# A change to a kernel

A Trainium2 kernel in raw Bass. Each change is traced through the code before it is run; then its result is given, and at the end why.

## The inputs

From the reference program:

~~~python
D_MODEL = 1024
BATCH = 1
SEQ = 512
DEPTH = 1
EPS = 1e-6
MLA_HEADS = 8
MLA_Q_LORA = 256
MLA_KV_LORA = 256
MLA_NOPE = 64
MLA_ROPE = 32
MLA_V = 64
MLA_QK = MLA_NOPE + MLA_ROPE
MLA_W = MLA_HEADS * MLA_V
ROPE_THETA = 10000.0
Q_BLOCK = 128
DN_HEADS = 8
DN_DK = 64
DN_DV = 64
DN_KW = DN_HEADS * DN_DK
DN_VW = DN_HEADS * DN_DV
DN_CONV = 5
DN_CHUNK = 64
MEM_TOKENS = 256
MEM_HEADS = 4
MEM_HD = 128
MEM_W = MEM_HEADS * MEM_HD
N_BRANCH = 3
D_FF = -(-8 * D_MODEL // (3 * 256)) * 256
IN_SIZES = (MLA_Q_LORA, MLA_KV_LORA, MLA_ROPE,
            DN_KW, DN_KW, DN_VW, DN_VW,
            2 * DN_HEADS, 2 * DN_HEADS,
            MEM_W,
            N_BRANCH * D_MODEL)
IN_COLS = sum(IN_SIZES)
kernel_name = "hybrid_mla_gdn_mem_encoder"
_drawn_inputs = setup_inputs
def setup_inputs(seed: int = 0) -> dict:
    key = jax.random.key(seed)
    ks = iter(jax.random.split(key, 40))
    f32 = jnp.float32
    nrm = lambda shape, fan_in: jax.random.normal(next(ks), shape, f32) * (fan_in ** -0.5)
    gain = lambda shape: 1.0 + 0.02 * jax.random.normal(next(ks), shape, f32)
    L = DEPTH
    x = jax.random.normal(next(ks), (BATCH, SEQ, D_MODEL), f32)
    mem = jax.random.normal(next(ks), (BATCH, MEM_TOKENS, D_MODEL), f32)
    positions = (jnp.arange(SEQ, dtype=jnp.int32)[None, :]
                 + jax.random.randint(next(ks), (BATCH, 1), 0, 4096, dtype=jnp.int32))
    a_log = jnp.log(jax.random.uniform(next(ks), (L, 2, DN_HEADS), f32, 1.0, 16.0))
    dt = jnp.exp(jax.random.uniform(next(ks), (L, 2, DN_HEADS), f32,
                                    float(np.log(1e-3)), float(np.log(1e-1))))
    dt_bias = dt + jnp.log(-jnp.expm1(-dt))
    return {
        "x": x,
        "mem": mem,
        "positions": positions,
        "norm_mix": gain((L, D_MODEL)),
        "w_in": nrm((L, D_MODEL, IN_COLS), D_MODEL),
        "mla_q_norm": gain((L, MLA_Q_LORA)),
        "mla_w_uq": nrm((L, MLA_Q_LORA, MLA_HEADS * MLA_QK), MLA_Q_LORA),
        "mla_kv_norm": gain((L, MLA_KV_LORA)),
        "mla_w_ukv": nrm((L, MLA_KV_LORA, MLA_HEADS * (MLA_NOPE + MLA_V)), MLA_KV_LORA),
        "dn_conv": nrm((L, DN_CONV, 2 * DN_KW + DN_VW), DN_CONV),
        "dn_a_log": a_log,
        "dn_dt_bias": dt_bias,
        "dn_out_norm": gain((L, DN_DV)),
        "mem_norm": gain((L, D_MODEL)),
        "mem_w_kv": nrm((L, D_MODEL, 2 * MEM_W), D_MODEL),
        "w_branch_mla": nrm((L, MLA_W, D_MODEL), MLA_W),
        "w_branch_dn": nrm((L, DN_VW, D_MODEL), DN_VW),
        "w_branch_mem": nrm((L, MEM_W, D_MODEL), MEM_W),
        "w_out": nrm((L, D_MODEL, D_MODEL), D_MODEL),
        "norm_ffn": gain((L, D_MODEL)),
        "ffn_w_gate_up": nrm((L, D_MODEL, 2 * D_FF), D_MODEL),
        "ffn_w_down": nrm((L, D_FF, D_MODEL), D_FF),
        "final_norm": gain((D_MODEL,)),
    }
def setup_inputs(seed=0):
    import zlib
    import numpy as np
    out = dict(_drawn_inputs(seed))
    spreads = {}
    factors = {'norm_mix': 4.131,
     'mla_q_norm': 21.451,
     'mla_kv_norm': 23.465,
     'dn_out_norm': 24.93,
     'mem_norm': 29.369,
     'norm_ffn': 13.97,
     'final_norm': 22.575}
    for name, (base, spread) in spreads.items():
        noise = np.random.default_rng([zlib.crc32(name.encode()), seed]).standard_normal(out[name].shape)
        drawn = base * np.exp(spread * noise) if base else spread * noise
        out[name] = __import__('jax').numpy.asarray(drawn.astype(out[name].dtype))
    for name, factor in factors.items():
        out[name] = (out[name] * factor).astype(out[name].dtype)
    return out
~~~

## The kernel

This version passes the check below. Parts that the changes do not touch are left out, as marked.

~~~python
from contextlib import ExitStack
import concourse.bass as bass
from concourse import mybir
import numpy as np
F32 = mybir.dt.float32
F32R = mybir.dt.float32r
BF16 = mybir.dt.bfloat16
I32 = mybir.dt.int32
ALU = mybir.AluOpType
ACT = mybir.ActivationFunctionType
AX = mybir.AxisListType
P = 128
SEQ, D = 512, 1024
NT, KD = SEQ // P, D // P
MEM = 256
NM = MEM // P
EPS = 1e-6
H, NOPE, ROPE, DV = 8, 64, 32, 64
QK = NOPE + ROPE
# ... lines 20 to 26 left out
NP = NF // 2
GU_ORDER = [i + NP * u for i in range(NP) for u in range(2)]
STEPS = 2 * NP
# ... lines 30 to 70 left out
def weight_blocks(w_in, w_uq, w_ukv, w_mem, w_br, w_out, w_gu):
# ... lines 72 to 82 left out
    for i, (k0, k) in enumerate(MV_PARTS):
# ... lines 84 to 88 left out
    for c in range(4):
        for b in range(3):
            out.append((("gate", c, b), [rows(w_in, C_GATE + b * D + 256 * c, 256)], KD, 256))
# ... lines 92 to 99 left out
def psum_uses():
# ... lines 101 to 128 left out
    for m in range(NM):
# ... lines 130 to 140 left out
    def heads(which, t):
        for g in range(2):
            turn((which, t, g), high)
# ... lines 144 to 174 left out
    for n in range(NT * H):
# ... lines 176 to 179 left out
        elif n < VALUES0:
# ... lines 181 to 183 left out
            elif i == 2:
# ... lines 185 to 188 left out
        last = g - 1
# ... lines 190 to 240 left out
    for n, f in enumerate(GU_ORDER):
        use(("g", f), (2 * n + 4) % 8)
        use(("u", f), (2 * n + 5) % 8)
    for group in (FIRST_FOUR, LAST_THREE):
        for i, m in enumerate(group):
# ... lines 246 to 248 left out
def hybrid_encoder_kernel(nc, tables, x, mem, positions, norm_mix, w_in, mla_q_norm, mla_w_uq, mla_kv_norm,
# ... lines 250 to 255 left out
    index = {b[0]: n for n, b in enumerate(blocks)}
# ... lines 257 to 260 left out
    RAW = 3
    ctx = ExitStack()
    with ctx:
# ... lines 264 to 273 left out
        KB = 1024
# ... lines 275 to 300 left out
        rstd = put("rstd", [P, 64])
# ... lines 302 to 325 left out
        x_tok = v("x_tok", [P, NT, D], 56)
        square = v("square", [P, D], 48)
# ... lines 328 to 340 left out
        mem_tok = v("mem_tok", [P, NM, D], 96)
        mkT = v("mkT", [P, MH, MEM], 96)
        mv_tok = v("mv_tok", [P, NM, 512], 100)
# ... lines 344 to 365 left out
        LT = [in_ring(f"LT{i}", [P, 2, 4, P], kb) for i, kb in enumerate((32, 36, 16, 0))]
# ... lines 367 to 378 left out
        w_sum = nc.dram_tensor("w_sum", (D_FF, D), F32, kind="Internal").ap()
# ... lines 380 to 389 left out
        x1 = v("x1", [P, NT, D], 90)
        square3 = v("square3", [P, D], 72)
        acts = v("acts", [P, NP, 7, 256], 0)
        sums_at = [(v0 + 77 * KB), hbase + 12 * KB, hbase + 20 * KB]
        a_hi = [at(f"a_hi{i}", [P, 4, 256], F32R, o) for i, o in enumerate(sums_at)]
        a_lo = [at(f"a_lo{i}", [P, 4, 256], F32R, o + 4 * KB) for i, o in enumerate(sums_at)]
        dw = [at(f"dw{i}", [P, 4, 512], F32, ring + 8 * KB * ((len(blocks) + i) % RAW)) for i in range(RAW)]
# ... lines 397 to 401 left out
        def sem(name):
            return ctx.enter_context(nc.semaphore(name))
# ... lines 404 to 410 left out
        vec_landed = sem("vec_landed")
        vec2_landed = sem("vec2_landed")
        first_landed = sem("first_landed")
# ... lines 414 to 420 stand in the diff
        fin_landed = sem("fin_landed")
        out_stored = sem("out_stored")
        consts_ready = sem("consts_ready")
# ... lines 424 to 429 left out
        xs_ready = sem("xs_ready")
# ... lines 431 to 491 left out
        dw_hi, dw_lo, step_used = sem("dw_hi"), sem("dw_lo"), sem("step_used")
# ... lines 493 to 515 left out
        def consumed(eng, n):
            kind, *i = blocks[n][0]
            last = {"dn": lambda: ("dn", 2 * i[0] + 1), "c": lambda: ("c", i[0], NT - 1), "mq": lambda: ("mq", 2 * i[0] + 1),
                    "mkv": lambda: ("mk", 2 * i[0] + 1) if i[0] < 2 else ("mv", NM - 1) if i[0] == 1 + len(MV_PARTS) else None,
# ... lines 520 to 537 left out
        def f32(ap):
            return ap.bitcast(F32)
# ... lines 540 to 544 left out
        def step_free(eng, s):
            if s < 2:
                filled(eng, ("u", GU_ORDER[NF - 2 + s]))
            elif s - 2 == NP - 1:
                filled(eng, ("M", FIRST_FOUR[-1], 1))
# ... lines 550 to 555 stand in the diff
            return t * 16 + d * 8
        VEC_ROWS = [(norm_mix[0], V_MIX, 8), (mem_norm[0], V_MEM, 8), (norm_ffn[0], V_FFN, 8),
                    (mla_q_norm[0], V_Q, 2), (mla_kv_norm[0], V_KV, 2)]
        ROOTS_BEFORE = {"x": 0, "mem": 2, "c": 3, "qk": 4, "o": 5, "ffn": 6, "final": 7}
        block = ctx.enter_context(nc.Block())
        @block.sync
        def _(sp):
            xt = x[0].rearrange("(t p) d -> t p d", p=P)
            for t in range(NT):
                sp.dma_start(x_tok[:, t, :], xt[t]).then_inc(x_landed[t], 16)
            def move_blocks():
                for g in range(NT):
                    sp.wait_ge(lt_ready, 2 * g + 2)
                    square_of = LT[g][:, :, :, :].rearrange("p u j n -> p (u j) n")
                    for k in range(P // BLOCK):
                        b = slice(BLOCK * k, BLOCK * k + BLOCK)
# ... lines 572 to 591 left out
            for n, (name, sources, k, width) in enumerate(blocks):
# ... lines 593 to 611 left out
                dst = w_raw[n % RAW][:, 0:k * width].rearrange("p (k n) -> p k n", k=k)
                if n == 0:
                    sp.dma_start(dst[:, 0:k // 2, :], sources[0][:, 0:k // 2, :]).then_inc(first_landed, 16)
                    sp.dma_start(dst[:, k // 2:k, :], sources[0][:, k // 2:k, :]).then_inc(w_landed[0], 32)
                    continue
                for s in sources:
                    c = s.shape[2]
                    sp.dma_start(dst[:, :, at_col:at_col + c], s).then_inc(w_landed[n % RAW], 32 // len(sources))
                    at_col += c
            upper, lower = (slice(0, D_FF // 2), slice(D_FF // 2, D_FF))
            left, right = slice(0, 512), slice(512, D)
# ... lines 623 to 626 left out
            for s in range(STEPS):
                if s < RAW:
                    sp.wait_ge(w_lo_done, NB - RAW + 1 + s)
                else:
                    sp.wait_ge(dw_lo, s - RAW + 1)
                i, slot, landed = s % NP, dw[s % 3], dw_landed[s % 3]
# ... lines 633 to 649 left out
        def _(pool):
# ... lines 651 to 655 left out
            half = slice(KD // 2 * 256, KD * 256)
            pool.wait_ge(w_hi_done, 1)
            pool.tensor_tensor(w_lo[0][:, half], w_raw[0][:, half], f32(w_hi[0][:, half]), ALU.subtract).then_inc(w_lo_done, 1)
# ... lines 659 to 671 left out
            def link(ins):
                link_n[0] += 1
                ins.then_inc(pool_done, 1)
                pool.wait_ge(pool_done, link_n[0])
            def rotate(xh, n, cb, sb, scratch, done, count, to=None):
# ... lines 677 to 680 left out
                for dst, half, table in ((t[0], lo_, cb), (t[1], hi_, sb), (t[2], lo_, sb)):
                    link_n[0] += 1
                    pool.tensor_tensor(dst, half, table, ALU.mult).then_inc(pool_done, 1)
                link(pool.tensor_tensor(t[3], hi_, cb, ALU.mult))
                link(pool.tensor_tensor(to[:, :, 0:w], t[0], t[1], ALU.subtract))
# ... lines 686 to 688 left out
            pool.tensor_tensor(c7_lo[:, :], c7_raw[:, :], f32(c7_hi[:, :]), ALU.subtract).then_inc(c7_split, 1)
# ... lines 690 to 701 left out
            for t in range(NT):
                kv_ = k_tok[:, t, :].rearrange("p (h n) -> p h n", n=DK)
                pool.tensor_tensor(kv_, kv_, heads(rstd[:, 32 + t * 8:32 + t * 8 + 8]), ALU.mult).then_inc(tok_ready, 1)
# ... lines 705 to 824 left out
            def copy_part(n):
                r = slice(D_FF // COPIES * n, D_FF // COPIES * (n + 1))
                pool.dma_start(w_sum[r, :], ffn_w_down[0][r, :]).then_inc(sum_begun, 16)
            def quarter_sum(n):
                part, which = divmod(n, 4)
                size = D_FF // 2 // (SUM_PARTS // 4)
                top = slice(size * part, size * (part + 1))
                low = slice(D_FF // 2 + top.start, D_FF // 2 + top.stop)
                left, right = slice(0, 512), slice(512, D)
                dst_r, dst_c, src_r, src_c = ((low, left, top, left), (low, right, low, left), (top, left, top, right),
                                              (top, right, low, right))[which]
# ... lines 836 to 844 left out
            def pair_sums(i):
# ... lines 846 to 848 left out
                pool.tensor_tensor(a(4), a(0), a(3), ALU.subtract).then_inc(act_sums, 1)
                pool.tensor_tensor(a(5), a(1), a(0), ALU.subtract).then_inc(act_sums, 1)
                pool.tensor_tensor(a(6), a(1), a(3), ALU.subtract).then_inc(act_sums, 1)
                pool.wait_ge(act_sums, 5 * i + 3)
                pool.tensor_tensor(a(1), a(2), a(3), ALU.subtract).then_inc(act_sums, 1)
                pool.wait_ge(act_sums, 5 * i + 4)
                pool.tensor_tensor(a(2), a(2), a(0), ALU.subtract).then_inc(act_sums, 1)
            for i in range(NP):
# ... lines 857 to 860 left out
                if i == NP - 1:
                    pool.wait_ge(dw_lo, 3)
                pair_sums(i)
# ... lines 864 to 869 stand in the diff
                pool.tensor_tensor(y_out[t][:, c], x1[:, t, c], fin_w[:, c], ALU.mult).then_inc(xw_ready, 1)
        @block.tensor
        def _(pe):
# ... lines 873 to 878 left out
            def by_feature(key, wname, c0, a_hi, a_lo, n=SEQ, k_n=KD, source=None, m=P):
                claim(pe, key)
                o, c1 = bank(key, m, n), c0 + m
                wh, wl = hi(wname), lo(wname)
                for k in range(k_n):
# ... lines 884 to 887 left out
                    last = product(o, wh[:, k, c0:c1], wl[:, k, c0:c1], a_hi[:, k, 0:n], a_lo[:, k, 0:n],
                                   k == 0, k == k_n - 1)
                last.then_inc(full(key), 1)
            def by_token(key, wname, c0, c1, a_hi, a_lo, t, k_n=KD, k0=0):
                claim(pe, key)
                o = bank(key, P, c1 - c0)
                wh, wl = hi(wname), lo(wname)
                for k in range(k_n):
                    m = product(o, a_hi[:, k0 + k, t * P:(t + 1) * P], a_lo[:, k0 + k, t * P:(t + 1) * P],
                                wh[:, k, c0:c1], wl[:, k, c0:c1], k == 0, k == k_n - 1)
# ... lines 898 to 901 left out
            pe.wait_ge(idle_ready, 1)
            idle_products(6)
            pe.wait_ge(vec_landed, 16 * 2)
# ... lines 905 to 920 stand in the diff
                else:
                    need(("dn", i))
                for j in range(2):
# ... lines 924 to 929 left out
            def latent(cb, t):
                key, tok, cols = ("c", cb, t), slice(t * P, (t + 1) * P), slice(CW * cb, CW * cb + CW)
                claim(pe, key)
                o = bank(key, P, CW)
                wh, wl = hi(("c", cb)), lo(("c", cb))
                for k in range(KD - 1):
                    product(o, hT_hi[:, k, tok], hT_lo[:, k, tok], wh[:, k, :], wl[:, k, :], k == 0, False)
                pe.wait_ge(c7_split, 1)
                product(o, hT_hi[:, KD - 1, tok], hT_lo[:, KD - 1, tok], c7_hi[:, cols], c7_lo[:, cols], False,
                        True).then_inc(full(key), 1)
            for cb in range(2):
                need(("c", cb))
                for t in range(NT):
                    latent(cb, t)
                pe.wait_ge(xs_ready, NT + NM)
                for k in range(4 * cb, 4 * cb + 4):
                    claim(pe, ("memT", k))
                    for t in range(NM):
                        m = pe.transpose(bank(("memT", k))[:, t * P:(t + 1) * P], mem_tok[:, t, k * P:(k + 1) * P], ident[:, :])
                    m.then_inc(full(("memT", k)), 1)
            for i in range(2):
                need(("mq", i))
                for j in range(2):
                    by_feature(("mq", 2 * i + j), ("mq", i), j * P, hT_hi, hT_lo)
            pe.wait_ge(xs_ready, 2 * NT + NM)
            for k in range(4):
                claim(pe, ("cT", k))
                for t in range(NT):
                    m = pe.transpose(bank(("cT", k))[:, t * P:(t + 1) * P], c_tok[:, t, 32 + k * P:32 + (k + 1) * P], ident[:, :])
                m.then_inc(full(("cT", k)), 1)
            for i in range(2):
# ... lines 961 to 977 left out
            def memory_values(n):
                if n == -1:
                    for i, (k0, kn) in enumerate(MV_PARTS):
                        name = ("mkv", 2 + i)
                        need(name)
                        wh, wl = hi(name), lo(name)
                        for j in range(NM):
                            key, tok = ("mv", j), slice(j * P, (j + 1) * P)
                            if i == 0:
                                claim(pe, key)
                            for k in range(kn):
                                m = product(bank(key), memT_hi[:, k0 + k, tok], memT_lo[:, k0 + k, tok], wh[:, k, :], wl[:, k, :],
# ... lines 990 to 994 left out
            def attention(name, nh, nk, q_of, k_of, v_of, width, beside=lambda n: None):
# ... lines 996 to 1010 left out
                def values(n):
                    t, h = divmod(n, nh)
                    key = (name, "O", t)
                    if n == 0:
                        for j in range(NM):
# ... lines 1016 to 1046 left out
            turn_out = attention("mem", MH, NM, lambda h: mqT[:, h, :], lambda h: mkT[:, h, :],
# ... lines 1048 to 1057 left out
            def head_T(which, t, ready):
                pe.wait_ge(ready, t + 1)
                for g in range(2):
                    key = (which, t, g)
# ... lines 1062 to 1119 left out
            def decay(kind, g, p):
                for d, key in ((0, ("Df", kind, g, p)), (1, ("Db", kind, g, p))):
                    pe.wait_ge(rows_ready, 2 + d)
                    claim(pe, key)
                    q = slice(32 * tile_of(g, d), 32 * tile_of(g, d) + 32)
                    pe.matmul(bank(key), lhs_rows[q, d, :], rhs_rows[q, d, p, :, :].rearrange("p j n -> p (j n)"), start=True,
                              stop=True).then_inc(full(key), 1)
            def pairs(kind, g, d):
# ... lines 1128 to 1132 left out
                for j in range(4):
                    for p in range(2):
                        key = (kind, g, d, p)
                        half = slice(64 * p, 64 * p + 64)
# ... lines 1137 to 1141 left out
            def beside_attention(n):
# ... lines 1143 to 1146 left out
                elif PREP0 <= n < VALUES0:
# ... lines 1148 to 1150 left out
                    elif i == 2:
# ... lines 1152 to 1273 left out
            def scan_queries(g):
                for d in range(2):
                    t = tile_of(g, d)
                    key = ("QS", g, d)
                    claim(pe, key)
                    for j in range(4):
                        m = pe.matmul(bank(key)[:, j * P:(j + 1) * P], dnT[:, j, t * P:(t + 1) * P], state[:, d, j, :],
                                      start=True, stop=True)
                    m.then_inc(full(key), 1)
# ... lines 1283 to 1324 left out
            for g in range(NT):
# ... lines 1326 to 1329 left out
                for s in range(FIRST, LEVELS):
# ... lines 1331 to 1342 left out
                        pairs("A", g, 0)
                        if g + 1 < NT:
                            first_inverse(g + 1)
# ... lines 1346 to 1359 stand in the diff
            scan_values(NT - 1)
            z_tile(1)
            scan_outputs(NT - 1)
# ... lines 1363 to 1383 left out
            def turn_x1(t, ks):
                released(pe, ("wo", ks[0] // 4, t))
                for k in ks:
# ... lines 1387 to 1392 left out
            for half in range(2):
                for kk in range(2):
# ... lines 1395 to 1397 left out
                    wh, wl = hi(("wo", half, kk)), lo(("wo", half, kk))
                    for t in range(NT):
# ... lines 1400 to 1402 left out
                        for k in range(4):
                            kg = 4 * kk + k
                            m = product(bank(key), mT_hi[:, kg, t * P:(t + 1) * P], mT_lo[:, kg, t * P:(t + 1) * P],
                                        wh[:, k, :], wl[:, k, :], kg == 0, kg == KD - 1)
# ... lines 1407 to 1416 left out
            def part_feature(key, f, c0, ks):
                if ks[0] == 0:
                    claim(pe, key)
                wh, wl = hi(("gu", f)), lo(("gu", f))
                for k in ks:
                    released(pe, ("h2T", k))
                    last = product(bank(key), wh[:, k, c0:c0 + P], wl[:, k, c0:c0 + P], hT_hi[:, k, :], hT_lo[:, k, :],
                                   k == 0, k == KD - 1)
                if ks[-1] == KD - 1:
                    last.then_inc(full(key), 1)
            def spread_rstd():
# ... lines 1428 to 1430 left out
                for t in range(NT):
                    m = pe.matmul(bank(key)[:, t * P:(t + 1) * P], rstd[:, t:t + 1].broadcast_to([P, P]), ident[:, :],
# ... lines 1433 to 1445 left out
            def down_product(s, m, a_unit, w_unit, tiles=(0, 1)):
                wh, wl, ah, al = step_in(s)
                c = slice(512 * w_unit, 512 * w_unit + 512)
                first, last = s % NP == 0, s % NP == NP - 1
                for t in tiles:
# ... lines 1451 to 1453 left out
                    r = slice(t * P, (t + 1) * P)
                    ins = product(bank(key), ah[:, a_unit, r], al[:, a_unit, r], wh[:, c], wl[:, c], first, last)
# ... lines 1456 to 1458 left out
            def step_ready(s):
                pe.wait_ge(dw_lo, s + 1)
                pe.wait_ge(a_lo_done, s + 1)
            for s in range(STEPS - 2):
# ... lines 1463 to 1465 left out
                if s != NP - 1:
                    ins.then_inc(step_used, 1)
            for m, a_unit, w_unit in ((3, 0, 2), (2, 1, 0)):
# ... lines 1469 to 1474 stand in the diff
                    down_product(s, 6, 2, 1, (t,))
        @block.scalar
        def _(act):
            link_n = [0]
            def link(ins):
                link_n[0] += 1
                ins.then_inc(act_done, 1)
                act.wait_ge(act_done, link_n[0])
            def A(o, i, f=ACT.Copy, **kw):
                return nc.scalar.activation(o, i, f, **kw)
# ... lines 1485 to 1497 left out
            def squares(src, scratch, dst, scale=1.0):
# ... lines 1499 to 1501 left out
                A(scratch, src, ACT.Square, scale=scale, accum_out=dst).then_inc(ssq_ready, 1)
            def root(which, out_, in_, t=0):
                act.wait_ge(ms_ready, ROOTS_BEFORE[which] + t + 1)
# ... lines 1505 to 1509 left out
            def split_T(key, dst, vec, cols=SEQ):
                filled(act, key)
                A(dst, bank(key, P, cols), scale=vcol[:, vec:vec + 1]).then_inc(split_hi, 1)
# ... lines 1513 to 1517 left out
            for t in range(NT):
                act.wait_ge(x_landed[t], 16)
                squares(x_tok[:, t, :], square[:, :], small[:, 0, t:t + 1])
# ... lines 1521 to 1524 left out
                if t % 2 == 1:
                    root("x", small[:, 2, t - 1:t + 1], small[:, 1, t - 1:t + 1], t // 2)
            def first_weights(k0, landed, target, done):
                act.wait_ge(landed, target)
                c = slice(k0 * 256, (k0 + KD // 2) * 256)
# ... lines 1530 to 1536 stand in the diff
                split_T(("hT", k), hT_hi[:, k, :], V_MIX + k)
            prep(("dn", 1))
            filled(act, ("vec2",))
            A(vcol[:, V_MEM:NV], bank(("vec2",), P, NV)[:, V_MEM:NV]).then_inc(free(("vec2",)), 1)
            released(act, ("vec2",))
            for i in range(6):
# ... lines 1543 to 1547 left out
                for j in range(2):
# ... lines 1549 to 1551 left out
                    A(dnT[:, ct, :], bank(("dn", ct)), scale=vcol[:, c:c + 1]).then_inc(conv_first, 1)
# ... lines 1553 to 1558 left out
            root("mem", small[:, 2, 32:32 + NM], small[:, 1, 32:32 + NM])
# ... lines 1560 to 1580 left out
            root("c", small[:, 2, 0:2 * NT], small[:, 1, 0:2 * NT])
# ... lines 1582 to 1584 left out
            link(A(dg[:, 4, :], dg[:, 4, :], ACT.Exp, scale=-1.0))
            link(A(dg[:, 4, :], dg[:, 4, :], ACT.Ln, bias=1.0))
            link(A(alog[:, :], alog[:, :], ACT.Exp))
            A(dg[:, 3, :], dg[:, 1, :], ACT.Exp, scale=-1.0).then_inc(dg_e, 1)
# ... lines 1589 to 1598 left out
            for i in range(2):
                prep(after(("mkv", i)))
                for j in range(2):
                    key = ("mk", 2 * i + j)
                    filled(act, key)
                    A(mkT[:, 2 * i + j, :], bank(key, P, 256), scale=MHD ** -0.5).then_inc(free(key), 1)
            prep(("mkv", 3))
            def memory_values(n):
                if n == 1:
                    prep(("mkv", 4))
                    prep(("uq", 0))
                    for j in range(NM):
# ... lines 1611 to 1613 left out
            def attention(name, nh, nk, base_n, dst, beside=lambda n: None):
                cols = nk * P
                for n in range(NT * nh):
# ... lines 1617 to 1626 left out
                    if h == 3 and t > 0:
                        out_T(name, t - 1, dst)
                    beside(n)
            def out_T(name, t, dst):
                key = (name, "oT", t)
                filled(act, key)
                ins = A(dst[:, :, t * P:(t + 1) * P], bank(key).rearrange("p (k n) -> p k n", k=4))
# ... lines 1634 to 1639 left out
            attention("mem", MH, NM, 0, oT_mem, memory_values)
            prep(("ukv", 0))
            out_T("mem", NT - 1, oT_mem)
            def heads_T(which, dst, t, ready):
                for g in range(2):
                    key = (which, t, g)
                    filled(act, key)
                    ins = A(dst[:, 4 * g:4 * g + 4, t * P:(t + 1) * P], bank(key, QK).rearrange("p (h n) -> p h n", h=4))
                    ins.then_inc(free(key), 1)
            for t in range(NT):
                if t >= 2:
                    filled(act, ("qT", t - 2, 1))
                for key, c0, c1 in ((("uqA", t), 0, 512), (("uqB", t), 512, 768)):
                    filled(act, key)
                    ins = A(qk_tok[:, t % 2, c0:c1], bank(key, P, c1 - c0), scale=QK ** -0.5)
# ... lines 1655 to 1666 left out
            root("qk", small[:, 2, :], small[:, 1, :])
            act.wait_ge(sq_ready, 2 * NT)
            for t in range(NT):
                for i, nm in enumerate(("kvA", "kvB")):
# ... lines 1671 to 1699 left out
            def gap(kind, g, p):
# ... lines 1701 to 1704 left out
                A(dec[:, p, :, :], bank(key).rearrange("p (h n) -> p h n", h=4), ACT.Relu, scale=-1.0).then_inc(free(key), 1)
# ... lines 1706 to 1708 left out
            def beside_attention(n):
# ... lines 1710 to 1713 left out
                elif PREP0 <= m < VALUES0:
# ... lines 1715 to 1719 left out
                    elif i == 2:
# ... lines 1721 to 1806 left out
            root("o", small[:, 2, 0:32], small[:, 1, 0:32])
# ... lines 1808 to 1835 left out
            def ffn_squares(half, t):
                released(act, ("wo", half, t))
                squares(x1[:, t, 512 * half:512 * half + 512], square3[:, 512 * half:512 * half + 512],
                        small[:, 0, NT * half + t:NT * half + t + 1], D ** -0.5)
# ... lines 1840 to 1851 left out
            prep(("gu", GU_ORDER[1]))
            root("ffn", small[:, 2, 0:NT], small[:, 1, 0:NT])
            filled(act, ("rbc",))
# ... lines 1855 to 1866 stand in the diff
                    n, first = factors(s), 3 if s < NP else 0
                    act.wait_ge(act_sums, 5 * (s % NP + 1))
                    A(ah[:, 0:n, :], acts[:, s % NP, first:first + n, :]).then_inc(a_hi_done, 1)
            for n, f in enumerate(GU_ORDER):
# ... lines 1871 to 1885 left out
            def final_squares(n):
                half, t = FINAL[n]
                act.wait_ge(x2_ready, n + 1)
                squares(x1[:, t, 512 * half:512 * half + 512], square4[:, 512 * half:512 * half + 512],
                        small[:, 0, NT * half + t:NT * half + t + 1], D ** -0.5)
            for s in range(1, STEPS):
# ... lines 1892 to 1906 left out
            root("final", small[:, 2, 0:2], small[:, 1, 0:2], 0)
# ... lines 1908 to 1911 left out
            for t in range(2):
                A(y_out[t], y_out[t], scale=rstd[:, 32 + t:33 + t]).then_inc(y_ready[t], 1)
            for n in (6, 7):
                final_squares(n)
            root("final", small[:, 2, 2:4], small[:, 1, 2:4], 1)
            act.wait_ge(rstd_final, 2)
            act.wait_ge(xw_ready, 6)
            for t in (2, 3):
                A(y_out[t][:, 0:512], y_out[t][:, 0:512], scale=rstd[:, 32 + t:33 + t]).then_inc(y_ready[t], 1)
        @block.vector
        def _(dve):
            link_n = [0]
            def link(ins):
                link_n[0] += 1
                ins.then_inc(dve_done, 1)
                dve.wait_ge(dve_done, link_n[0])
            def tt(o, a, b, op):
                return dve.tensor_tensor(o, a, b, op)
            def prep(name):
# ... lines 1931 to 1935 left out
                tt(w_lo[n % 2][:, 0:size], w_raw[n % RAW][:, 0:size], f32(w_hi[n % 2][:, 0:size]),
                   ALU.subtract).then_inc(w_lo_done, 1)
# ... lines 1938 to 1944 left out
            def rsqrt(which, cols, width, dst, t=0, done=None, begun=False):
                if not begun:
                    mean_squares(cols, width)
# ... lines 1948 to 1959 stand in the diff
                    link(ins)
            def split_T(n, key, dst_hi, dst_lo, vec, cols=SEQ):
                dve.wait_ge(split_hi, n + 1)
                ins = dve.scalar_tensor_tensor(out=dst_lo, in0=bank(key, P, cols), scalar=vcol[:, vec:vec + 1],
# ... lines 1964 to 1981 stand in the diff
            tt(w_lo[0][:, half], w_raw[0][:, half], f32(w_hi[0][:, half]), ALU.subtract).then_inc(first_lo, 1)
            for k in range(KD):
                split_T(k, ("hT", k), hT_hi[:, k, :], hT_lo[:, k, :], V_MIX + k)
            dve.wait_ge(w_lo_done, 1)
            prep(("dn", 1))
            for i in range(6):
# ... lines 1988 to 1992 left out
                if i == 5:
                    dve.wait_ge(ssq_ready, NT + NM)
                    dve.tensor_scalar(small[:, 1, 32:32 + NM], small[:, 0, 32:32 + NM], 1.0 / D, EPS, ALU.mult,
# ... lines 1996 to 2027 left out
            root_of("mem", slice(32, 32 + NM), rstd[:, 32:32 + NM])
            for t in range(NM):
                dve.tensor_scalar(mem_tok[:, t, :], mem_tok[:, t, :], rstd[:, 32 + t:33 + t], None,
                                  ALU.mult).then_inc(xs_ready, 1)
# ... lines 2032 to 2039 left out
            root_of("c", slice(0, 2 * NT), rstd[:, 0:2 * NT])
            dve.wait_ge(c_copied, 2 * NT)
            for t in range(NT):
                dve.tensor_scalar(c_tok[:, t, 32:CW], c_tok[:, t, 32:CW], rstd[:, t:t + 1], None, ALU.mult)
                dve.tensor_scalar(c_tok[:, t, CW:2 * CW - 32], c_tok[:, t, CW:2 * CW - 32], rstd[:, NT + t:NT + t + 1], None,
                                  ALU.mult).then_inc(xs_ready, 1)
# ... lines 2046 to 2070 left out
                    dve.tensor_reduce(smax[:, n % 4:n % 4 + 1], bank((name, "S", n), P, cols), AX.X, ALU.max,
                                      negate=True).then_inc(max_ready, 1)
# ... lines 2073 to 2113 left out
            tt(dg[:, 5, :], dg[:, 1, :], dg[:, 0, :], ALU.subtract).then_inc(gc_ready, 1)
# ... lines 2115 to 2118 left out
            attention("mem", MH, NM, 0, query_weights)
# ... lines 2120 to 2128 left out
            mean_squares(slice(0, 64), 1.0)
# ... lines 2130 to 2135 left out
            for d in range(2):
                dve.tensor_copy(rowq[:, d, :, 0:8], gc_top[:, d])
                tt(rowq[:, d, :, 8:16], gc_all[:, d], gc_top[:, d], ALU.subtract)
                dve.tensor_scalar(rowq[:, d, :, 16:24], gc_top[:, d], -1.0, None, ALU.mult)
                link(tt(rowq[:, d, :, 24:32], gc_top[:, d], gc_all[:, d], ALU.subtract))
            dve.wait_ge(nb_ready, 1)
            tt(neg_bexp[:, :], neg_beta[:, :], dg[:, 4, :], ALU.mult).then_inc(rowq_ready, 1)
            rsqrt("qk", slice(0, 64), 1.0, rstd[:, :], begun=True)
            dve.tensor_scalar(rstd[:, 0:32], rstd[:, 0:32], DK ** -0.5, None, ALU.mult).then_inc(rstd_dn, 1)
            dve.wait_ge(kr_roped, 1)
            for t in range(NT):
# ... lines 2147 to 2150 left out
                dst = qk_tok[:, t % 2, :].rearrange("p (h n) -> p h n", n=QK)
                for i, nm in enumerate(("kvA", "kvB")):
                    key = (nm, t)
                    dve.wait_ge(k_copied, 2 * t + i + 1)
                    dve.tensor_copy(dst[:, 4 * i:4 * i + 4, 0:NOPE],
                                    bank(key).rearrange("p (h n) -> p h n", n=128)[:, :, 0:NOPE]).then_inc(free(key), 1)
                kr = krot[:, t:t + 1, :].broadcast_to([P, H, ROPE])
                dve.tensor_copy(dst[:, :, NOPE:QK], kr).then_inc(k_placed, 1)
# ... lines 2159 to 2179 left out
            def gap(kind, g, p):
# ... lines 2181 to 2183 left out
                dve.scalar_tensor_tensor(out=dec[:, p, :, :], in0=quad(key), scalar=0.0, in1=dec[:, p, :, :], op0=ALU.min,
                                         op1=ALU.subtract).then_inc(free(key), 1)
# ... lines 2186 to 2195 left out
            def beside_attention(n):
# ... lines 2197 to 2199 left out
                elif n < 2:
                    rows_spread(n)
                elif PREP0 <= m < VALUES0:
                    g, i = divmod(m - PREP0, 5)
                    for p in range(2):
                        if i == p:
                            gap("L", g, p)
                        elif i == 3:
                            upper(g, p)
                        elif i == 4:
# ... lines 2210 to 2303 left out
            def scan_queries(g):
                for d in range(2):
                    t = tile_of(g, d)
                    key, c = ("QS", g, d), col(t, d)
                    filled(dve, key)
                    out_ = o_tok[:, t, :] if g == 1 else scaled[d][:, :]
                    ins = tt(out_.rearrange("p (h n) -> p h n", n=DV), bank(key).rearrange("p (h n) -> p h n", n=DV),
                             heads(dg[:, 4, c:c + 8]), ALU.mult)
                    if g > 1:
                        link(ins)
                        released(dve, ("O", NT - 1 - g, 1 - d))
                        ins = tt(o_tok[:, t, :], o_tok[:, t, :], scaled[d][:, :], ALU.add)
                    ins.then_inc(free(key), 1)
# ... lines 2317 to 2323 left out
            def scan_update(g):
                for d in range(2):
# ... lines 2326 to 2329 left out
                    for p in range(2):
                        h = slice(64 * p, 64 * p + 64)
                        src, dst = quad(key)[h, :, h], state[h, d, :, h]
                        if g == 0:
                            ins = dve.tensor_copy(dst, src)
                        else:
                            ins = tt(dst, src, state_g[h, d, :, h], ALU.add)
# ... lines 2337 to 2339 left out
            for g in range(NT):
# ... lines 2341 to 2345 left out
                for s in range(FIRST, LEVELS):
# ... lines 2347 to 2359 left out
                    if s == 5:
                        gap("A", g, 1)
                        if last > 0:
                            scan_queries(last)
# ... lines 2364 to 2376 left out
            scan_queries(NT - 1)
# ... lines 2378 to 2387 left out
            link(tt(small[:, 3, 0:32], rstd[:, 0:32], rstd[:, 0:32], ALU.mult))
            link(tt(small[:, 0, 0:32], small[:, 0, 0:32], small[:, 3, 0:32], ALU.mult))
            rsqrt("o", slice(0, 32), DV, rstd[:, 32:64])
            link(tt(rstd[:, 32:64], rstd[:, 32:64], rstd[:, 0:32], ALU.mult))
            for t in range(NT):
                ov = o_tok[:, t, :].rearrange("p (h n) -> p h n", n=DV)
                tt(ov, ov, heads(rstd[:, 32 + t * 8:32 + t * 8 + 8]), ALU.mult).then_inc(o_norm, 1)
            prep(("gate", 0, 1))
            for b, src in ((0, oT_mla), (2, oT_mem)):
                dve.wait_ge(osplit_hi, 1 + b // 2)
                tt(oT_lo[:, b, :, :], src[:, :, :], f32(oT_hi[:, b, :, :]), ALU.subtract).then_inc(osplit_lo, 1)
# ... lines 2399 to 2408 left out
            tt(oT_lo[:, 1, :, :], oT_dn[:, :, :], f32(oT_hi[:, 1, :, :]), ALU.subtract).then_inc(osplit_lo, 1)
            for c in range(4):
# ... lines 2411 to 2435 left out
                for j in range(2):
                    dve.wait_ge(merge_hi, 2 * c + j + 1)
                    tt(mT_lo[:, 2 * c + j, :], part[:, j, :], f32(mT_hi[:, 2 * c + j, :]), ALU.subtract).then_inc(merge_lo, 1)
# ... lines 2439 to 2455 left out
            dve.wait_ge(ssq_ready, 3 * NT + NM)
# ... lines 2457 to 2461 left out
            root_of("ffn", slice(0, NT), rstd[:, 0:NT], 0, rstd_ffn)
            dve.wait_ge(rstd_ffn, 1)
            minus = rstd[:, 8:8 + NT]
            link(dve.tensor_scalar(minus, rstd[:, 0:NT], -1.0, None, ALU.mult))
            released(dve, ("rbc",))
            def step_difference(s):
                if s < NP:
                    step_landed(dve, s)
                    d = dw[s % 3]
                    tt(d[:, 0, :], d[:, 0, :], d[:, 3, :], ALU.subtract).then_inc(dw_diff, 1)
            def acts_rest(s):
                _, _, ah, al = step_in(s)
                n, first = factors(s), 3 if s < NP else 0
                dve.wait_ge(a_hi_done, s + 1)
# ... lines 2476 to 2485 stand in the diff
                if n == NF - 1:
                    step_difference(0)
                    step_difference(1)
# ... lines 2489 to 2496 left out
                dst = acts[:, f % NP, 0:4, :].rearrange("p (a u) b -> p u a b", u=2)[:, f // NP]
                tt(dst, in_two(gate_act[:, n % 2, :]), in_two(bank(key)), ALU.mult).then_inc(free(key), 1)
            def add_to(row, half, t, src, sign=1):
                tile = 2 * row + t
                c = x1[:, tile, 512 * half:512 * half + 512]
                scale = (rstd if sign > 0 else minus)[:, tile:tile + 1]
                return dve.scalar_tensor_tensor(out=c, in0=src, scalar=scale, in1=c, op0=ALU.mult, op1=ALU.add)
            def take(m, t, *places):
                key = ("M", m, t)
                filled(dve, key)
                for n, (row, half, sign) in enumerate(places):
# ... lines 2508 to 2518 left out
            def final_means(b):
                dve.wait_ge(ssq_ready, 3 * NT + NM + 4 * b + 4)
                dve.scalar_tensor_tensor(out=small[:, 1, 2 * b:2 * b + 2], in0=small[:, 0, 2 * b:2 * b + 2], scalar=EPS,
                                         in1=small[:, 0, NT + 2 * b:NT + 2 * b + 2], op0=ALU.add, op1=ALU.add).then_inc(ms_ready, 1)
            for s in range(1, STEPS):
# ... lines 2524 to 2557 left out
            root_of("final", slice(0, 2), rstd[:, 32:34], 0, rstd_final)
# ... lines 2559 to 2565 left out
            root_of("final", slice(2, 4), rstd[:, 34:36], 1, rstd_final)
            dve.wait_ge(rstd_final, 2)
            dve.wait_ge(fin_landed, 16)
            for t in (2, 3):
                dve.scalar_tensor_tensor(out=y_out[t][:, 512:D], in0=x1[:, t, 512:D], scalar=rstd[:, 32 + t:33 + t],
                                         in1=fin_w[:, 512:D], op0=ALU.mult, op1=ALU.mult).then_inc(y_right[t], 1)
# ... lines 2572 to 2574 left out
def kernel(**inputs):
# ... lines 2576 to 2585 left out
    out = nc.dram_tensor("out_0_dram", (1, SEQ, D), _mybir.dt.float32, kind="ExternalOutput").ap()
# ... lines 2587 to 2589 left out
~~~

## The check

Each version is built for the chip and then run in the instruction-level simulator with its race detector on. The run must end, and the outputs must be finite and agree with the reference within bounds. A version can fail by a data race, a semaphore race, a deadlock, NaN or inf, wrong values, a read of memory that it has not written, or a refusal by the build. The simulator fills memory that was never written with NaN and refuses most reads of bytes that still belong to an earlier tile.

## Change 1, to the kernel above

~~~diff
--- before.py
+++ after.py
@@ -414,7 +414,7 @@
         first_hi = sem("first_hi")
         first_lo = sem("first_lo")
         idle_ready = sem("idle_ready")
-        xs_right = sem("xs_right")
+        xs_left = sem("xs_left")
         x_rstd = sem("x_rstd")
         mem_landed = sem("mem_landed")
         x1_landed = sem("x1_landed")
@@ -550,6 +550,8 @@
             else:
                 eng.wait_ge(step_used, s - 1 - (s - 2 > NP - 1))
         factors = lambda s: 4 if s < NP else 3
+        def units_of(s):
+            return [slice(2, 3), slice(0, 2)] if s == STEPS - 1 else [slice(0, factors(s))]
         tile_of = lambda g, d: g if d == 0 else NT - 1 - g
         HALVES = [(slice(0, 64), slice(64, P)), (slice(64, P), slice(0, 64))]
         def col(t, d):
@@ -864,6 +866,7 @@
             pool.wait_ge(a_lo_done, NT + 1)
             pool.dma_start(fin_w, final_norm.partition_broadcast(P)).then_inc(fin_landed, 16)
             pool.wait_ge(fin_landed, 16)
+            pool.wait_ge(dw_lo, STEPS + 1)
             for n, (half, t) in enumerate(FINAL[:6]):
                 c = slice(512 * half, 512 * half + 512)
                 pool.wait_ge(x2_ready, n + 1)
@@ -905,16 +908,24 @@
             claim(pe, ("vec",))
             pe.transpose(bank(("vec",), P, V_MEM), vrow[0:V_MEM, :], ident[0:V_MEM, 0:V_MEM]).then_inc(full(("vec",)), 1)
             idle_products(14)
-            for t in range(NT):
-                pe.wait_ge(xs_ready, t + 1)
-                for k in range(KD):
-                    if (t, k) == (NT - 1, KD // 2):
-                        pe.wait_ge(xs_right, 1)
+            def turn_x(t, ks):
+                for k in ks:
                     if t == 0:
                         claim(pe, ("hT", k))
                     m = pe.transpose(bank(("hT", k))[:, t * P:(t + 1) * P], x_tok[:, t, k * P:(k + 1) * P], ident[:, :])
                     if t == NT - 1:
                         m.then_inc(full(("hT", k)), 1)
+            for t in range(2):
+                pe.wait_ge(xs_ready, t + 1)
+                turn_x(t, range(KD))
+            pe.wait_ge(xs_ready, 3)
+            turn_x(2, range(KD // 2))
+            pe.wait_ge(xs_left, 1)
+            turn_x(3, range(KD // 2))
+            pe.wait_ge(xs_ready, 4)
+            turn_x(2, range(KD // 2, KD))
+            pe.wait_ge(xs_ready, 5)
+            turn_x(3, range(KD // 2, KD))
             for i in range(6):
                 if i == 0:
                     pe.wait_ge(first_lo, 1)
@@ -1346,14 +1357,14 @@
                     level_second(g, s)
                     if s == 4:
                         decay("A", g, 0)
-                    if s == 5 and last > 0:
-                        scan_queries(last)
                     if s == 6:
                         if last >= 0:
                             scan_update(last)
                         pairs("A", g, 1)
                     if s < LEVELS - 1:
                         level_turn(g, s)
+                    if s == 5 and last > 0:
+                        scan_queries(last)
             scan_keys(NT - 1)
             scan_queries(NT - 1)
             z_tile(0)
@@ -1469,6 +1480,8 @@
                 for s in (STEPS - 2, STEPS - 1):
                     if m == 3:
                         step_ready(s)
+                    elif s == STEPS - 1:
+                        pe.wait_ge(dw_lo, STEPS + 1)
                     down_product(s, m, a_unit, w_unit)
             for t in range(2):
                 for s in (STEPS - 2, STEPS - 1):
@@ -1530,7 +1543,7 @@
                 A(w_hi[0][:, c], w_raw[0][:, c]).then_inc(done, 1)
             first_weights(0, first_landed, 16, first_hi)
             act.wait_ge(x_rstd, 2)
-            A(x_tok[:, NT - 1, D // 2:D], x_tok[:, NT - 1, D // 2:D], scale=rstd[:, NT - 1:NT]).then_inc(xs_right, 1)
+            A(x_tok[:, NT - 1, 0:D // 2], x_tok[:, NT - 1, 0:D // 2], scale=rstd[:, NT - 1:NT]).then_inc(xs_left, 1)
             first_weights(KD // 2, w_landed[0], 32, w_hi_done)
             released(act, ("vec",))
             for k in range(KD):
@@ -1855,12 +1868,13 @@
             A(rbc[:, :], bank(("rbc",))).then_inc(free(("rbc",)), 1)
             def step_rounded(s):
                 wh, _, _, _ = step_in(s)
-                n = factors(s)
                 step_free(act, s)
                 step_landed(act, s)
                 if s < NP:
                     act.wait_ge(dw_diff, s + 1)
-                A(wh[:, 0:512 * n], dw[s % 3][:, 0:n, :].rearrange("p a b -> p (a b)")).then_inc(dw_hi, 1)
+                for units in units_of(s):
+                    c = slice(512 * units.start, 512 * units.stop)
+                    A(wh[:, c], dw[s % 3][:, units, :].rearrange("p a b -> p (a b)")).then_inc(dw_hi, 1)
             def acts_rounded(s):
                 if s < STEPS:
                     _, _, ah, _ = step_in(s)
@@ -1948,12 +1962,16 @@
                 root_of(which, cols, dst, t, done)
             def root_of(which, cols, dst, t=0, done=None):
                 ms, root, tmp = (small[:, i, cols] for i in range(1, 4))
+                def times(o, a, b):
+                    if which != "final":
+                        return tt(o, a, b, ALU.mult)
+                    return dve.scalar_tensor_tensor(out=o, in0=a, scalar=1.0, in1=b, op0=ALU.mult, op1=ALU.mult)
                 dve.wait_ge(root_ready, ROOTS_BEFORE[which] + t + 1)
                 link(dve.reciprocal(root, root))
-                link(tt(tmp, root, root, ALU.mult))
-                link(tt(tmp, tmp, ms, ALU.mult))
+                link(times(tmp, root, root))
+                link(times(tmp, tmp, ms))
                 link(dve.tensor_scalar(tmp, tmp, -0.5, 1.5, ALU.mult, ALU.add))
-                ins = tt(dst, root, tmp, ALU.mult)
+                ins = times(dst, root, tmp)
                 if done:
                     ins.then_inc(done, 1)
                 else:
@@ -1964,18 +1982,19 @@
                                                in1=f32(dst_hi), op0=ALU.mult, op1=ALU.subtract)
                 ins.then_inc(free(key), 1)
             dve.memset(f32(idle[:, :]), 0.0).then_inc(idle_ready, 1)
-            def scaled_x(t, n=D):
-                dve.tensor_scalar(x_tok[:, t, 0:n], x_tok[:, t, 0:n], rstd[:, t:t + 1], None, ALU.mult).then_inc(xs_ready, 1)
+            def scaled_x(t, c=slice(0, D)):
+                dve.tensor_scalar(x_tok[:, t, c], x_tok[:, t, c], rstd[:, t:t + 1], None, ALU.mult).then_inc(xs_ready, 1)
             dve.wait_ge(ssq_ready, 2)
             rsqrt("x", slice(0, 2), D, rstd[:, 0:2], 0, x_rstd)
             dve.wait_ge(x_rstd, 1)
             scaled_x(0)
+            scaled_x(1)
             mean_squares(slice(2, 4), D, 4)
-            scaled_x(1)
             rsqrt("x", slice(2, 4), D, rstd[:, 2:4], 1, x_rstd, True)
             dve.wait_ge(x_rstd, 2)
-            scaled_x(2)
-            scaled_x(3, D // 2)
+            scaled_x(2, slice(0, D // 2))
+            scaled_x(2, slice(D // 2, D))
+            scaled_x(3, slice(D // 2, D))
             released(dve, ("vec",))
             half = slice(0, KD // 2 * 256)
             dve.wait_ge(first_hi, 1)
@@ -2476,10 +2495,11 @@
                 tt(al[:, 0:n, :], acts[:, s % NP, first:first + n, :], f32(ah[:, 0:n, :]), ALU.subtract).then_inc(a_lo_done, 1)
             def step_rest(s):
                 wh, wl, _, _ = step_in(s)
-                n = factors(s)
-                dve.wait_ge(dw_hi, s + 1)
-                tt(wl[:, 0:512 * n], dw[s % 3][:, 0:n, :].rearrange("p a b -> p (a b)"), f32(wh[:, 0:512 * n]),
-                   ALU.subtract).then_inc(dw_lo, 1)
+                for n, units in enumerate(units_of(s)):
+                    c = slice(512 * units.start, 512 * units.stop)
+                    dve.wait_ge(dw_hi, s + 1 + n)
+                    tt(wl[:, c], dw[s % 3][:, units, :].rearrange("p a b -> p (a b)"), f32(wh[:, c]),
+                       ALU.subtract).then_inc(dw_lo, 1)
             for n, f in enumerate(GU_ORDER):
                 if n > 0:
                     prep(after(("gu", f)))
~~~

### Trace

**Step 1, the diff in order.**
- `xs_right` becomes `xs_left`; the number of semaphores stays equal.
- `units_of(s)` is new. It gives `slice(2, 3)` then `slice(0, 2)` for s = STEPS - 1, else one slice.
- Pool waits `dw_lo` >= STEPS + 1 before writing `y_out`.
- PE replaces its x transposes by `turn_x` (banks `("hT", k)`, semaphores `xs_ready` and `xs_left`).
- PE issues `scan_queries(last)` after `level_turn(g, 5)`.
- PE waits `dw_lo` >= STEPS + 1 for m = 2 at the last step.
- ACT scales the left half of x tile 3 instead of the right.
- ACT rounds the last step in two pieces, with two `dw_hi` increments.
- DVE `root_of` uses `scalar_tensor_tensor` for "final".
- DVE `scaled_x` takes a column slice. There are now five calls, and `mean_squares` moves behind the second.
- DVE `step_rest` works in pieces, with two `dw_lo` increments for the last step.

**Step 2, x scaling against the transposes.** The DVE calls raise `xs_ready` thus: tile 0 gives 1, tile 1 gives 2, tile 2 columns 0:512 gives 3, tile 2 columns 512:1024 gives 4, tile 3 columns 512:1024 gives 5. ACT covers tile 3 columns 0:512 and raises `xs_left` to 1. All 4 x 1024 columns are scaled exactly once. PE turns tiles 0 and 1 at 1 and 2, tile 2 k 0..3 at 3, tile 3 k 0..3 at `xs_left` 1, tile 2 k 4..7 at 4, and tile 3 k 4..7 at 5. Each wait matches its writer.

**Step 3, the hT banks.** Is `full(("hT", k))` raised too early? For k = 0 the PE order is t = 0, 1, 2, 3, and for k = 7 it is the same. The increment sits on t = NT - 1, and matmuls complete in program order as the Trainium skill's TensorE page states. The claim is still made at t = 0. This part holds.

**Step 4, rstd for x.** Both engines scale tile 3 after `x_rstd` >= 2. `rstd[:, 2:4]` is written by the `root_of` instruction that raises it. `scaled_x(1)` needs only `rstd[:, 1]`, ready at `x_rstd` 1. The moved `mean_squares(slice(2, 4), D, 4)` still stands before `rsqrt(..., True)`, which relies on it.

**Step 5, who else counts `xs_ready`?** The old x part gave four increments: `scaled_x` for tiles 0, 1, 2 and the left half of 3. Then `for t in range(NM)` over `mem_tok` gave 5 and 6, and the c loop gave 7 to 10. The printed waits fit those totals: `pe.wait_ge(xs_ready, NT + NM)` is 6 and `pe.wait_ge(xs_ready, 2 * NT + NM)` is 10. The new x part ends at 5. `mem_tok` tile 0 now gives 6, `mem_tok` tile 1 gives 7, and c tiles 0 to 3 give 8, 9, 10, 11. The diff contains no hunk at either later wait.

**Step 6, consequence at memT.** PE with cb = 0 passes the wait at 6, when only `mem_tok[:, 0, :]` is known scaled. It then issues `pe.transpose(..., mem_tok[:, t, k * P:(k + 1) * P], ident)` for t = 0 and 1. DVE writes `mem_tok[:, 1, :]` in place in the instruction whose increment is the seventh. Nothing in this wait orders that write before the read.

Does another wait on the path close it? Before it come `need(("c", 0))`, `pe.wait_ge(c7_split, 1)` (Pool) and the claims. The weights of c 0 follow the dn blocks, and their preparation appears to fall in the dn loop, ahead of `root_of("mem", ...)`. The body of that loop is left out, so this is likely but not shown. `claim(pe, ("memT", k))` depends on the previous user of a bank, also left out. No printed line gives the missing order.

**Step 7, consequence at cT.** PE passes the wait at 10 after c tile 2. It then transposes `c_tok[:, t, 32 + k * P:...]` for t = 0..3. Tile 3 is scaled by two DVE instructions, and only the second raises 11. So this wait alone does not order the DVE writes of both halves of tile 3 before the PE reads. Just before this wait come `need(("mq", i))` and the claims of mq, and after it the claims of cT. This is a second threshold left one short.

**Step 8, the last down step.** With STEPS - 1 earlier steps giving one increment each, the last step's pieces give `dw_hi` STEPS and STEPS + 1. DVE waits s + 1 + n, which is the same pair, and `dw_lo` ends at STEPS + 1. PE `step_ready(STEPS - 1)` waits STEPS, which covers unit 2, columns 1024:1536. Product m = 3 uses `w_unit` 2, so it agrees. Product m = 2 uses unit 0 after STEPS + 1, and m = 6 uses unit 1 later still. The largest sync wait is STEPS - RAW, below the split. Pool's wait at STEPS + 1 is attainable, and its `y_out` writes follow both reads of `dw`.

**Step 9, `root_of("final")`.** The form computes (a * 1.0) * b on fp32 SBUF tiles on DVE, equal to the product. Each link still waits for the previous result. It is a legal operand set with no change of value.

**Step 10, `scan_queries` moved.** PE now issues `level_turn(g, 5)` before `QS`, while DVE waits for `QS` at s == 5 after `gap("A", g, 1)`. If DVE evacuates level_second after its `scan_queries`, PE would wait on DVE and DVE on PE for g = 2. The DVE lines around and the order in `psum_uses` are left out, so this stays open. It would in any case be met well after the memory branch. The state read remains before `scan_update`, since DVE must receive QS first.

**Step 11, weighing.** The firmest fault is the shifted count of `xs_ready`: one extra increment, with two old thresholds left one short. PE then reads `mem_tok` tile 1 while DVE may still be scaling it. A race detector should report that first, before any wrong value or the possible stall of step 10. The forecast is a data race.

Verdict before the run: it fails with a data race (chance of passing: 5 in 100).

### Result

The version failed with a data race.

~~~text
RaceCondition: Single-core race (core 0)
READ(mem_tok_111) without proper synchronization with prior op WRITE(mem_tok_111) which is DVE instruction #90, but this READ is only synchronized with DVE instructions through #89.
Prior Instruction I-8486 : DVE TensorScalarPtr out=[dt.float32@mem_tok_111_set+1024:[[2048, 128], [1, 1024]]] in=[dt.float32@mem_tok_111_set+1024:[[2048, 128], [1, 1024]], dt.float32@rstd_73_set+33:[[64, 128], [1, 1]]] op0=AluOpType.mult reverse0=False op1=AluOpType.bypass reverse1=False apply_transpose=False is_tensor_scalar_addr=False is_scalar_tensor_tensor=False is_tensor_tensor_scan=False negate_second_output=False  update:S[xs_ready]++1
Current Instruction I-1546 :  PE Matmult out=[dt.float32@psum_set+2688:[[4096, 128], [1, 128]]] in=[dt.float32@ident_49_set:[[128, 128], [1, 128]], dt.float32@mem_tok_111_set+1024:[[2048, 128], [1, 128]]] start_tensor_calc=True stop_tensor_calc=True is_transpose=True tile_size=(128, 128) tile_position=(0, 0)  update:S[bank_full5]++1
~~~

## Trying a fix

Steps 5 and 6 found it. Write I-8486 (DVE #90, `mem_tok` +1024, `rstd` +33) scales memory tile 1 and raises `xs_ready` to 7. PE read I-1546 of that tile is covered only through #89, tile 0's write at 6. Step 7's wait at 10 is one short from the same cause.

~~~diff
--- before.py
+++ after.py
@@ -923,7 +923,7 @@
             pe.wait_ge(xs_left, 1)
             turn_x(3, range(KD // 2))
+            pe.wait_ge(x_rstd, 3)
+            turn_x(2, range(KD // 2, KD))
             pe.wait_ge(xs_ready, 4)
-            turn_x(2, range(KD // 2, KD))
-            pe.wait_ge(xs_ready, 5)
             turn_x(3, range(KD // 2, KD))
             for i in range(6):
@@ -1983,6 +1983,6 @@
                 ins.then_inc(free(key), 1)
             dve.memset(f32(idle[:, :]), 0.0).then_inc(idle_ready, 1)
-            def scaled_x(t, c=slice(0, D)):
-                dve.tensor_scalar(x_tok[:, t, c], x_tok[:, t, c], rstd[:, t:t + 1], None, ALU.mult).then_inc(xs_ready, 1)
+            def scaled_x(t, c=slice(0, D), done=xs_ready):
+                dve.tensor_scalar(x_tok[:, t, c], x_tok[:, t, c], rstd[:, t:t + 1], None, ALU.mult).then_inc(done, 1)
             dve.wait_ge(ssq_ready, 2)
             rsqrt("x", slice(0, 2), D, rstd[:, 0:2], 0, x_rstd)
@@ -1994,5 +1994,5 @@
             dve.wait_ge(x_rstd, 2)
             scaled_x(2, slice(0, D // 2))
-            scaled_x(2, slice(D // 2, D))
+            scaled_x(2, slice(D // 2, D), x_rstd)
             scaled_x(3, slice(D // 2, D))
             released(dve, ("vec",))
~~~

The right half of tile 2 raises `x_rstd` to 3, so x gives `xs_ready` 4 again and the unchanged waits at 6 and 10 cover both memory tiles and all c tiles, as would any left-out wait. All five PE stages stay. The third `x_rstd` increment follows DVE's wait for 2, so the printed waits for 1 and 2 stay sound. Left-out uses of `x_rstd` and step 10's bank order are the remaining risks; a pass is likely. Chance of passing: 88 in 100.

The patched version passed the check.

The run confirms that the counts hold again: both waits, 6 and 10, pass in the simulator; the patched version was not run on a chip. The patch cures the fault and gives up nothing of the change. "All five PE stages" counts the loop over tiles 0 and 1 as one; as executed, PE has six x waits, five fed by DVE and one, on `xs_left`, by ACT. Coverage of left-out waits was a guess. Raising the two PE waits to 7 and 11 is another place to mend, but any left-out wait on `xs_ready` would need the same recount.

## Why change 1 failed

The deciding rule comes from the code and the message: a counting wait covers only as many increments as it names. In the earlier passing kernel x gave four, so 6 covered both memory tiles and 10 all c tiles.

A chip would be exposed too: the Trainium skill's overview says engines synchronize only through semaphores and calls unsynchronized access to one memory a real hazard. The transpose could take unscaled `mem_tok` values; whether timing would hide this was not tested.

The trace in hindsight. The forecast was right. Step 5 decided it with its recount of `xs_ready`, and step 6 names the reported pair.

Step 6 left open whether an unseen wait covered the write; the message shows none did. Step 7's `c_tok` tile 3 is not named by the message; in the patched version the wait for 10 again counts every c tile. Step 10 rested on left-out DVE lines; the patched version keeps the moved `scan_queries` and ends, so in the simulator there is no deadlock there. The same pass supports steps 8 and 9 in the simulator.

To carry over. When a change adds or removes increments of a shared counting semaphore, for example by splitting one producer instruction into several, recount every later wait on it, including those that guard other buffers in hunks the change leaves alone.
